# A change to a kernel

A Trainium2 kernel in raw Bass. Each change is traced through the code before it is run; then its result is given, and at the end why.

## The inputs

From the reference program:

~~~python
D_MODEL = 1024
BATCH = 1
SEQ = 256
DEPTH = 2
CONV_CH = 512
N_HEADS = 8
HEAD_DIM = 64
ATTN_CH = N_HEADS * HEAD_DIM
D_MIX = CONV_CH + ATTN_CH
D_IN = 2 * CONV_CH + 3 * ATTN_CH
CONV_K = 31
GRID_W = 64
WIN_R = 8
WIN_C = 16
Q_CB = 16
N_CB = GRID_W // Q_CB
BAND_C = Q_CB + WIN_C
D_FF = 2816
N_EXPERTS = 8
TOP_K = 2
D_FF_EXPERT = 3584
MOE_BLK = 128
N_DENSE = (DEPTH + 1) // 2
N_MOE = DEPTH // 2
D_PLE = 256
LN_EPS = 1e-5
DEEPNORM_ALPHA = (2.0 * DEPTH) ** 0.25
DEEPNORM_BETA = (8.0 * DEPTH) ** -0.25
CTX_LEN = 256
ATT_HEADS = 8
ATT_KV_HEADS = 2
ATT_HEAD_DIM = 64
ATT_WIDTH = ATT_HEADS * ATT_HEAD_DIM
KV_WIDTH = ATT_KV_HEADS * ATT_HEAD_DIM
WINDOW = 128
BLOCK = 128
ROPE_BASE = 10000.0
M_HEADS = 4
M_HEAD_DIM = 128
M_WIDTH = M_HEADS * M_HEAD_DIM
CONV_K_2 = 5
CHUNK = 128
N_DIR = 2
MIX_WIDTH = ATT_WIDTH + M_WIDTH
EPS = 1e-6
IN_COLS = 2 * ATT_WIDTH + 2 * KV_WIDTH + 5 * M_WIDTH + 2 * N_DIR * M_HEADS
_drawn_inputs = setup_inputs
def setup_inputs(seed=0):
    out = dict(first_inputs(seed))
    for name, value in second_inputs(seed + 1).items():
        if name != "x":
            out[name + "_2"] = value
    return out
def setup_inputs(seed=0):
    import zlib
    import numpy as np
    out = dict(_drawn_inputs(seed))
    spreads = {}
    factors = {'b_in': 4.811,
     'conv_b': 4.771,
     'conv_ln_g': 8.0,
     'conv_ln_b': 8.0,
     'rpb': 8.0,
     'ple_gate_b': 8.0,
     'b_ada_2': 5.401,
     'norm_g_2': 8.0,
     'conv_b_2': 176.654,
     'sink_2': 8.0,
     'head_g_2': 8.0,
     'final_g_2': 23.657}
    for name, (base, spread) in spreads.items():
        noise = np.random.default_rng([zlib.crc32(name.encode()), seed]).standard_normal(out[name].shape)
        drawn = base * np.exp(spread * noise) if base else spread * noise
        out[name] = __import__('jax').numpy.asarray(drawn.astype(out[name].dtype))
    for name, factor in factors.items():
        out[name] = (out[name] * factor).astype(out[name].dtype)
    return out
~~~

## The kernel

This version passes the check below. Parts that the changes do not touch are left out, as marked.

~~~python
from contextlib import ExitStack
import numpy as np
import concourse.bass as bass
from concourse import mybir
F32 = mybir.dt.float32
ALU = mybir.AluOpType
ACT = mybir.ActivationFunctionType
AX = mybir.AxisListType
P = 128
T = 256
TT = T // P
D = 1024
# ... lines 13 to 15 left out
CC = CONV_CH // P
# ... lines 17 to 29 left out
M_HEADS = 4
M_DH = 128
# ... lines 32 to 37 left out
GW = UC // KC
# ... lines 39 to 89 left out
        count, last = had.get(slot, (0, -1))
# ... lines 91 to 102 left out
    def all(self, name):
        a, n = self.at[name]
        return slice(a, a + n)
# ... lines 106 to 127 left out
PC, CN = param_columns(), const_columns()
def build(nc, weights, params, consts, x_t, ctx_t, p_t, rel, out):
    with ExitStack() as ctx:
        def sb(name, shape):
            return ctx.enter_context(nc.sbuf_tensor(name, shape, F32))
        ring = sb("ring", [P, SLOTS, UC])
        par = sb("par", [P, PC.n])
        con = sb("con", [P, CN.n])
# ... lines 136 to 140 left out
        ps = ctx.enter_context(nc.psum_tensor("ps", [P, 8, 512], F32))
# ... lines 142 to 154 left out
        cut = carver(small, 400)
# ... lines 156 to 164 left out
        gi, gf, lf, labs = cut(4, 8), cut(4, 8), cut(4, 8), cut(4, 8)
        cut = carver(work, WORK)
# ... lines 167 to 183 left out
        cut = carver(relb.rearrange("p a b c -> p (a b c)"), TT * HEADS * T)
        xg, little_y = cut(KC, SEL), cut(512)
        little_s, little_at = cut(2, COL), cut(2, COL)
        cut = carver(ple.rearrange("p a b -> p (a b)"), KC * T)
        sel_t, y_sb = cut(PAIRS + 1, T), cut(D)
        cut = carver(h_tok.rearrange("p a b -> p (a b)"), TT * D)
        pair_s, pair_a, pair_at, little_part = cut(2, GW), cut(2, GW), cut(2, GW), cut(512)
        cut = carver(work[:, GLU + 2 * UC:PROB - TT * HEADS * T], 1144)
        sel, gate_row = cut(TT, SEL), cut(T)
        cut = carver(work[:, TAIL:], WORK - TAIL)
# ... lines 194 to 198 left out
        cut = carver(work, WORK)
        xn = cut(KC, 2 * T)
        cqk = cut(2 * M_HEADS, 2 * T)
# ... lines 202 to 209 left out
        mv = cut(4, M_HEADS, M_DH + 1)
        mos, hs = cut(4, M_HEADS * M_DH), cut(4, M_HEADS * M_DH)
        state = cut(2 * M_HEADS, M_DH + 1)
        first_wqk, first_wqk_t, first_kw = cut(M_HEADS, P), cut(M_HEADS, P), cut(M_HEADS, P)
        std2, rstd2 = cut(2 * T), cut(2 * T)
        rope_t = std2[:, 0:T]
        prob2_flat = hs.rearrange("p a b -> p (a b)")
        pt2_flat = mos.rearrange("p a b -> p (a b)")
# ... lines 218 to 227 stand in the diff
        last_wqk, last_kw = (v.rearrange("p (a b) -> p a b", b=P) for v in (std2, rstd2))
        wqk, wqk_t, kw = (first_wqk, last_wqk), (first_wqk_t, last_wqk_t), (first_kw, last_kw)
        inter_s = (first_inter_s, last_inter_s)
        names = """weights_used inputs_loaded late_loaded rel_loaded rel_ready out_stored
# ... lines 232 to 234 left out
            mix_biased mix_added ple_copied ple_gate ple_out logits_out gate_exp chosen_out places_out
            crowded_out h_turned ffn_silu ffn_act res_added
            order_out res_ready moe_sel moe_sel_g xg_a xg_d selt_out grow_out
            pair_silu pair_act pair_at_out pair_y_a pair_y_d scattered
# ... lines 239 to 245 stand in the diff
            att_scored att_max att_exp att_prob att_turned att_out x_added
            pad_zeroed dve_order""".split()
        s = {n: ctx.enter_context(nc.semaphore(n)) for n in names}
        weights_in = [ctx.enter_context(nc.semaphore(f"weights_in{i}")) for i in range(MOE_SLOTS)]
        late_in = [ctx.enter_context(nc.semaphore(f"late_in{i}")) for i in range(3)]
        bank_full = [ctx.enter_context(nc.semaphore(f"bank_full{i}")) for i in range(8)]
# ... lines 252 to 256 left out
        ident, ones, zeros = con[:, CN.all("ident")], con[:, CN.all("ones")], con[:, CN.all("zeros")]
# ... lines 258 to 274 left out
            return [(l, i, qt) for i in range(CC) for qt in range(4 if l == 0 else 2)]
        def att_rounds(l):
            return len(att_pairs(l)) + 4
        ATT = {it: n + 1 for n, it in enumerate(att_pairs(0) + att_pairs(1))}
# ... lines 279 to 285 stand in the diff
        def scan_no(l, j, d):
            return 8 * l + 2 * j + d + 1
        def state_no(l, j, d):
            return 7 * l + 1 if j < 0 else 7 * l + 2 + 2 * j + d
        def key_no(l, j, d):
            return 6 * l + 2 * j + d + 1
        def has_rows(l, j, d):
            return l == 0 or ORDER[d][j] < TT
        ROW = {}
# ... lines 295 to 300 left out
        def _(eng):
# ... lines 302 to 305 left out
            def fill(key, bank, read_by):
                if readers[bank] is not None:
                    eng.wait_ge(*readers[bank])
                count[bank] += 1
                placed[key] = (bank, count[bank])
                readers[bank] = read_by
                return ps[:, bank, :]
# ... lines 313 to 320 left out
            def mm(o, lhs, rhs, start, stop, **kw):
                ins = eng.matmul(o, lhs, rhs, start=start, stop=stop, **kw)
                if release[0]:
                    ins.then_inc(s["weights_used"], int(release[0]))
                    release[0] = 0
                return ins
# ... lines 327 to 479 left out
            def moe():
                G = GROUPS_EXPERT
                order = moe_order()
# ... lines 483 to 585 left out
                def scatter(pair):
# ... lines 587 to 589 left out
                    for part in range(4):
                        b = (5, 6, 2, 3)[part] if final else 5 + part % 2
                        o = fill(("scatter", pair, part), b, (s["scattered"], 4 * pair + part + 1))
                        for f in range(2):
                            c = 2 * part + f
                            last = mm(o[:, f * T:f * T + T], y_sb[:, c * P:c * P + P], sel_t[:, pair, :], True, not final)
                            if final:
                                own = slice(64 * (c // 4), 64 * (c // 4) + 64)
# ... lines 598 to 654 left out
            def ffn():
# ... lines 656 to 662 left out
                for g in range(GROUPS_DENSE + 1):
                    if g < GROUPS_DENSE:
# ... lines 665 to 671 left out
                        for c in range(2):
                            features(w, c * P, ps[:, b + c, T:2 * T], xc, T).then_inc(bank_full[b + c], 1)
# ... lines 674 to 688 left out
            def block2_first(l):
                n_q = 2 * T if l == 0 else T
# ... lines 691 to 701 left out
                for c in range(CC + 1):
# ... lines 703 to 706 left out
                    mm(o[:, 0:T], con[:, CN.all("rot")], src, True, True).then_inc(bank_full[b], 1)
                for c in range(CC):
# ... lines 709 to 711 left out
                    features(w, (c % 2) * P, o[:, 0:n_q], xn, n_q).then_inc(bank_full[c], 1)
# ... lines 713 to 722 left out
            def feature_pieces(key, w, at, o, n, bank):
                return pieces(key, o[:, 0:n], lambda c: w[:, c * GW + at:c * GW + at + P], lambda c: xn[:, c, 0:n],
                              bank)
            def token_pieces(key, w, t, o, bank):
                return pieces(key, o[:, 0:GW], lambda c: xn[:, c, t * P:t * P + P], lambda c: w[:, c * GW:(c + 1) * GW],
                              bank)
            def block2_second(l):
                n_q = 2 * T if l == 0 else T
                for k, c in enumerate(CHUNKS2):
# ... lines 732 to 734 left out
                    yield from feature_pieces(("pre", l, c), w, (c % 2) * P, o, n_q if c < M_HEADS else 2 * T, k % 2)
                for u in range(2):
                    w = next_unit()
                    for t in range(4):
                        o = fill(("mv", l, u, t), t % 2, (s["mv_copied"], 8 * l + 4 * u + t + 1))
                        yield from token_pieces(("mv", l, u, t), w, t, o, t % 2)
            def block2_third(l):
                n_q = 2 * T if l == 0 else T
                q_tiles = 4 if l == 0 else 2
# ... lines 744 to 756 stand in the diff
                eng.wait_ge(s["vg_out"], 4 * (l + 1))
                for n in range(att_rounds(l)):
                    if 2 <= n < len(items) + 2:
# ... lines 760 to 762 left out
                        for half in range(2):
                            o = fill(("at",) + item + (half,), 5 + half, (s["att_turned"], 2 * k - 1 + half))
                            for kt in range(4 if item[2] < TT else 2):
# ... lines 766 to 779 left out
                    if 3 <= n < len(items) + 3:
# ... lines 781 to 787 left out
                        for kt in range(kts):
                            vt = kt if qt < TT else TT + kt
                            for half in range(2):
                                at = (2 * (k % 2) + half) * 2 * T + kt * P
                                last = mm(o2[DH * half:DH * half + DH, qt * P:qt * P + P],
                                          vtok[:, vt, DH * half:DH * half + DH], pt2_flat[:, at:at + P],
                                          kt == 0, kt == kts - 1)
                        if qt == (3 if l == 0 else 1):
                            last.then_inc(bank_full[b], 1)
                    yield
# ... lines 798 to 895 stand in the diff
            def mlstm_beside_projections(l):
                scan, rest = mlstm(l), block2_third(l)
                total = (32 if l == 0 else 16) - SCAN_START[l]
                now[0] = -1
                next(scan)
                for _ in range(SCAN_START[l]):
                    next(rest)
                for n in range(SCAN_YIELDS):
# ... lines 904 to 979 left out
        def tile(eng, *key):
            b, n = placed[key]
            eng.wait_ge(bank_full[b], n)
            return ps[:, b, :]
        @block.sync
        def _(eng):
            eng.dma_start(con[:, 0:CN.early], consts[:, 0:CN.early]).then_inc(s["inputs_loaded"], 16)
# ... lines 987 to 1020 left out
        def _(eng):
# ... lines 1022 to 1064 left out
            def block1_attention(l, filler):
                for i in range(HEADS + 4):
# ... lines 1067 to 1071 left out
                    if i < HEADS:
                        k = HEADS * l + i + 1
                        eng.wait_ge(s["nbr_max"], k)
                        for t in range(TT):
                            eng.activation(prob1[:, i % 3, t, :], prob1[:, i % 3, t, :], ACT.Exp,
                                           bias=rmax[:, i % 3, t:t + 1], accum_out=rsum[:, i % 3, t:t + 1])\
# ... lines 1078 to 1087 left out
            def ple_products(l):
# ... lines 1089 to 1092 left out
                for c in range(KC):
# ... lines 1094 to 1096 left out
                    eng.activation(sig_sb[:, c % 2, :], o[:, 0:T], ACT.Sigmoid,
                                   bias=par[:, PC(f"ple_gate_b{l}", c)]).then_inc(s["ple_gate"], 1)
# ... lines 1099 to 1106 left out
            def moe():
# ... lines 1108 to 1141 left out
                with eng.If(is_over != 0):
                    with eng.Fori(0, EXPERTS - 1) as it:
# ... lines 1144 to 1146 left out
                        eng.activation(gate_row, ps[:, 6, 0:T], ACT.Copy).then_inc(s["late_row_out"], 1)
                        for g in range(G):
# ... lines 1149 to 1152 left out
                            eng.activation(silu_sb[:, 0], ps[:, 4:6, 0:T], ACT.Silu).then_inc(s["late_silu"], 1)
            def ffn():
                for g in range(GROUPS_DENSE):
                    for c in range(2):
                        b = 4 + 2 * (g % 2) + c
                        eng.wait_ge(bank_full[b], before_ffn[b] + g // 2 + 1)
                        eng.activation(silu_sb[:, g % 2, c, :], ps[:, b, 0:T], ACT.Silu).then_inc(s["ffn_silu"], 1)
            def block2_first(l):
                n_q = 2 * T if l == 0 else T
# ... lines 1162 to 1168 left out
                for c in range(CC):
                    o = tile(eng, "az", l, c)
                    eng.activation(azs[:, c, 0:n_q], o[:, 0:n_q], ACT.Silu).then_inc(s["azs_out"], 1)
                eng.wait_ge(s["lf_abs"], l + 1)
                eng.activation(labs, labs, ACT.Exp, scale=-1.0).then_inc(s["lf_ln"], 1)
                eng.wait_ge(s["lf_ln"], 2 * l + 1)
                eng.activation(labs, labs, ACT.Ln, bias=con[:, CN("one")]).then_inc(s["lf_ln"], 1)
# ... lines 1176 to 1192 left out
            def block2_third(l):
                n_q = 2 * T if l == 0 else T
                q_tiles = 4 if l == 0 else 2
                for c in range(M_HEADS):
                    yield "mz", l, c
                    o = tile(eng, "mz", l, c)
                    eng.activation(mzs[:, c, 0:n_q], o[:, 0:n_q], ACT.Copy).then_inc(s["mz_copied"], 1)
                for u in range(2):
                    for t in range(q_tiles):
                        yield "mo", l, u, t
                        o = tile(eng, "mo", l, u, t)
                        eng.activation(mos[:, t, u * GW:(u + 1) * GW], o[:, 0:GW], ACT.Copy)\
                            .then_inc(s["mo_copied"], 1)
            def copies_until(copies, waiting, n):
                while waiting[0] is not None and finished[waiting[0]] < n:
                    waiting[0] = next(copies, None)
            def block2_attention(l):
                items = att_pairs(l)
                for n in range(att_rounds(l)):
# ... lines 1212 to 1220 left out
                    if n < len(items):
# ... lines 1222 to 1225 left out
                        for half in range(2):
                            bias = rmax[:, k % 4, half:half + 1]
# ... lines 1228 to 1234 left out
            def attention_beside_projections(l):
                attention, copies = block2_attention(l), block2_second(l)
                waiting = [next(copies)]
                for n in range(att_rounds(l)):
                    copies_until(copies, waiting, n)
                    next(attention)
                assert next(attention, "ended") == "ended"
                copies_until(copies, waiting, att_rounds(l))
            def mlstm(l):
                for k, c in enumerate(CHUNKS2):
                    eng.wait_ge(s["conv2_acc"], 8 * l + k + 1)
# ... lines 1246 to 1264 stand in the diff
                                n = 2 * half + h
                                ins = eng.activation(inter_s[d][:, n, :], o[:, h * 129:h * 129 + 129], ACT.Copy,
                                                     scale=wt[:, 0, 4 * d + n:4 * d + n + 1])
                        ins.then_inc(s["inter_scaled"], 1)
                    def turned(d):
# ... lines 1270 to 1296 stand in the diff
                    copies_until(copies, waiting, n)
                assert next(scan, "ended") == "ended"
                copies_until(copies, waiting, SCAN_YIELDS)
                q_tiles = 4 if l == 0 else 2
                eng.wait_ge(s["mo_copied"], 8 * l + 2 * q_tiles)
                eng.activation(mos[:, 0:q_tiles, :], mos[:, 0:q_tiles, :], ACT.Sigmoid).then_inc(s["mos_out"], 1)
                eng.wait_ge(s["mz_copied"], 4 * (l + 1))
                n_q = 2 * T if l == 0 else T
                eng.activation(mzs[:, :, 0:n_q], mzs[:, :, 0:n_q], ACT.Silu).then_inc(s["mzs_out"], 1)
            def mlstm_std(l):
                tiles = 4 if l == 0 else 2
                eng.wait_ge(s["mh_sumsq"], l + 1)
                n = tiles * M_HEADS
# ... lines 1310 to 1312 left out
            eng.dma_start(con[:, CN.early:], consts[:, CN.early:]).then_inc(s["late_loaded"], 16)
# ... lines 1314 to 1349 left out
        def _(eng):
            order = [0]
            conv_before = {}
            def link(ins):
                order[0] += 1
                ins.then_inc(s["dve_order"], 1)
                eng.wait_ge(s["dve_order"], order[0])
            def rows(v, a):
                return v.unsqueeze(1).broadcast_to([P, a, v.shape[1]])
# ... lines 1359 to 1391 left out
            def conv(l):
                eng.wait_ge(s["glu_out"], CC * (l + 1))
                first = order[0]
                for tap in range(CONV_K):
                    for j in range(CC):
                        w = par[:, PC(f"conv_w{l}", j * CONV_K + tap)]
                        src = glu[:, j, tap:tap + T]
                        if tap:
                            eng.wait_ge(s["dve_order"], first + (tap - 1) * CC + j + 1)
# ... lines 1401 to 1408 left out
                        else:
                            ins.then_inc(s["dve_order"], 1)
                            order[0] += 1
                eng.wait_ge(*source(f"conv{l}", 0))
                eng.wait_ge(s["dve_order"], order[0])
            def values(l):
                for j in range(2):
                    o = tile(eng, "v", l, j)
                    bias = rows(par[:, PC(f"b_v{l}", j * GW, GW)], TT)
                    eng.tensor_tensor(v1[:, :, j * GW:(j + 1) * GW], o.rearrange("p (a b) -> p a b", b=GW), bias,
                                      ALU.add).then_inc(s["v_out"], 1)
            def conditions(l):
                o = tile(eng, "mod", l)
                m = mod[:, l]
                bias = par[:, PC.all(f"b_ada{l}")].unsqueeze(2).broadcast_to([P, 3 * KC, 2])
# ... lines 1424 to 1452 left out
            def routing():
# ... lines 1454 to 1461 left out
                for t in range(TT):
                    other = logits[:, t, :].unsqueeze(1).broadcast_to([P, 8, 8])
                    own = logits[:, t, :].unsqueeze(2).broadcast_to([P, 8, 8])
# ... lines 1465 to 1481 left out
                eng.tensor_tensor(slot_of, in_order, rank_t, ALU.mult).then_inc(s["dve_order"], 1)
# ... lines 1483 to 1487 left out
            def by_tokens():
                first = con[:, CN.all("before")].rearrange("p (a b) -> p a b", b=8)
                more, equal = spread[:, 0], spread[:, 1]
                other, own = counts.unsqueeze(1).broadcast_to([P, 8, 8]), counts.unsqueeze(2).broadcast_to([P, 8, 8])
# ... lines 1492 to 1503 left out
            def choose():
                iota = con[:, CN.all("slot")]
                for t in range(TT):
                    pairs = sel[:, t, 0:PAIRS * P].rearrange("p (a b) -> p a b", b=P)
                    own = by_rank[:, t].unsqueeze(2)
# ... lines 1509 to 1516 left out
                for t in range(TT):
                    pairs, pairs_g = (v[:, t, 0:PAIRS * P].rearrange("p (a b) -> p a b", b=P) for v in (sel, sel_g))
                    own = by_rank[:, 2 + t].unsqueeze(2)
# ... lines 1520 to 1537 left out
            def moe():
# ... lines 1539 to 1549 left out
                for n in range(STEPS + 1):
# ... lines 1551 to 1556 left out
                    if i == 0:
# ... lines 1558 to 1565 left out
                        if c < CELLS:
                            v = silu_sb[:, c % 2]
                            eng.wait_ge(s["first_silu"], c + 1)
                            eng.tensor_tensor(v, v, rows(gate_row, 2), ALU.mult).then_inc(s["first_weighted"], 1)
# ... lines 1570 to 1597 left out
                with eng.If(is_over != 0):
                    eng.sem_inc(s["late_down"], 1)
                    eng.sem_inc(s["late_added"], 4)
                    with eng.Fori(0, EXPERTS - 1) as it:
# ... lines 1602 to 1605 left out
                        for g in range(G):
                            v = silu_sb[:, 0]
                            eng.wait_ge(s["late_silu"], G * it + (g + 1))
                            eng.tensor_tensor(v, v, rows(gate_row, 2), ALU.mult).then_inc(s["late_weighted"], 1)
                            eng.wait_ge(s["late_weighted"], G * it + (g + 1))
                            eng.tensor_tensor(act_sb[:, 0], v, ps[:, 4:6, T:2 * T], ALU.mult).then_inc(s["late_act"], 1)
                        eng.wait_ge(s["late_down"], G * it + (G + 1))
                        for b in range(4):
                            add(ps[:, b, :], b).then_inc(s["late_added"], 1)
# ... lines 1615 to 1627 left out
            def ffn():
                for g in range(GROUPS_DENSE):
                    for c in range(2):
                        eng.wait_ge(s["ffn_silu"], 2 * g + c + 1)
                        eng.tensor_tensor(act_sb[:, g % 2, c, :], silu_sb[:, g % 2, c, :],
                                          ps[:, 4 + 2 * (g % 2) + c, T:2 * T], ALU.mult).then_inc(s["ffn_act"], 1)
# ... lines 1634 to 1656 left out
            def gates2(l):
# ... lines 1658 to 1664 left out
                eng.scalar_tensor_tensor(out=labs, in0=gf, scalar=-1.0, in1=gf, op0=ALU.mult, op1=ALU.max)\
                    .then_inc(s["lf_abs"], 1)
            def conv2(l):
                for k in range(0, 2 * M_HEADS, 2):
# ... lines 1669 to 1672 left out
                    for tap in range(CONV_K2):
                        for c in (c2, c2 + 1):
# ... lines 1675 to 1680 left out
                            else:
                                eng.wait_ge(s["dve_order"], conv_before[c])
# ... lines 1683 to 1686 left out
                            else:
                                ins.then_inc(s["dve_order"], 1)
# ... lines 1689 to 1692 left out
            def rope(l):
                for c in range(CC + 1):
                    o = tile(eng, "rope", l, c)
                    v = aq[:, c, 0:T] if c < CC else ak[:, 0:T]
                    link(eng.tensor_tensor(rope_t, o[:, 0:T], con[:, CN.all("sin")], ALU.mult))
                    link(eng.tensor_tensor(v, v, con[:, CN.all("cos")], ALU.mult))
                    eng.tensor_tensor(v, v, rope_t, ALU.add).then_inc(s["rope_out"], 1)
                    eng.wait_ge(s["rope_out"], 5 * l + c + 1)
            def gate_sums(l):
# ... lines 1702 to 1709 stand in the diff
                for d in range(2):
# ... lines 1711 to 1762 stand in the diff
                    eng.wait_ge(s["decay_out"], ROW[l, j, d])
                    eng.scalar_tensor_tensor(out=wqk[d].rearrange("p a b -> p (a b)"), in0=o, scalar=SC,
                                             in1=decay[:, 4 * d:4 * d + 4, :].rearrange("p a b -> p (a b)"),
                                             op0=ALU.mult, op1=ALU.mult).then_inc(s["qk_weighted"], 1)
                def state_change(j, d):
                    if has_rows(l, j, d):
                        for half in range(2):
                            tile(eng, "inter", l, j, d, half)
                    for half in range(2):
                        o = tile(eng, "ds", l, j, d, half)
# ... lines 1773 to 1779 stand in the diff
                def output(j, d):
                    r = ROW[l, j, d]
                    t = ORDER[d][j]
# ... lines 1783 to 1796 stand in the diff
                    if j % 2 == 0:
                        eng.tensor_tensor(to, num[:, :, 0:M_DH], inv, ALU.mult).then_inc(s["mh_out"], 1)
                    else:
# ... lines 1800 to 1809 stand in the diff
                        keys(j, 1)
                    if row_work:
# ... lines 1812 to 1818 stand in the diff
                        output(j, 0)
                        output(j, 1)
            def mlstm_post(l):
                tiles = 4 if l == 0 else 2
                n = tiles * M_HEADS
                h2 = hs[:, 0:tiles, :].rearrange("p a b -> p (a b)")
                o2 = mos[:, 0:tiles, :].rearrange("p a b -> p (a b)")
                h3 = hs[:, 0:tiles, :].rearrange("p a (b c) -> p (a b) c", c=M_DH)
# ... lines 1827 to 1830 left out
                eng.tensor_reduce(rms_s[:, 0:n], o3, AX.X, ALU.add).then_inc(s["mh_sumsq"], 1)
# ... lines 1832 to 1887 left out
            def attention_beside_conv(l):
                attention, conv = block2_attention(l), conv2(l)
                waiting = next(conv)
                for n in range(att_rounds(l)):
                    next(attention)
                    for _ in range(2):
                        if waiting is not None and (waiting[0] == "more" or finished[waiting] + 2 <= n):
                            waiting = next(conv, None)
# ... lines 1896 to 1954 left out
def weight_units(a):
# ... lines 1956 to 1995 left out
    A = 512
    at = dict(aq=0, ak=A, av=A + 128, az=A + 256, mq=2 * A + 256, mk=3 * A + 256, mv=4 * A + 256, mo=5 * A + 256,
              mz=6 * A + 256, mi=7 * A + 256, mf=7 * A + 264)
    def pairs(base, i):
        return [(base + i * DH, base + i * DH + DH), (base + (i + 4) * DH, base + (i + 4) * DH + DH)]
    for l in range(DEPTH):
# ... lines 2002 to 2015 left out
        rows = [wo[r[0]:r[1]] for i in range(CC) for r in pairs(0, i)] + [wo[A:]]
        whole(np.concatenate(rows, axis=0))
# ... lines 2018 to 2043 left out
def const_tile():
# ... lines 2045 to 2060 left out
    tok = np.arange(T)
# ... lines 2062 to 2111 left out
~~~

## The check

Each version is built for the chip and then run in the instruction-level simulator with its race detector on. The run must end, and the outputs must be finite and agree with the reference within bounds. A version can fail by a data race, a semaphore race, a deadlock, NaN or inf, wrong values, a read of memory that it has not written, or a refusal by the build. The simulator fills memory that was never written with NaN and refuses most reads of bytes that still belong to an earlier tile.

## Change 1, to the kernel above

~~~diff
--- before.py
+++ after.py
@@ -218,10 +218,10 @@
         last_inter_s = cut(M_HEADS, M_DH + 1)
         cs_b, cs_t, cum_a = cut(4, 8), cut(4, 8), cut(4, 8)
         m_run, m_end, m_row, nm_row, c_max, a_max = (cut(8) for _ in range(6))
-        ex, wt = cut(4, 8), cut(4, 8)
+        ex, wt_pair = cut(4, 8), cut(2, 4, 8)
         den, rms_s, rms_i = cut(M_HEADS), cut(4 * M_HEADS), cut(4 * M_HEADS)
         cut = carver(work[:, pre_at:pre_at + 8 * 2 * SEG2], 8 * 2 * SEG2)
-        adiag, amask, decay = cut(8, P), cut(8, P), cut(8, P)
+        amask, decay = cut(8, P), cut(8, P)
         num, first_inter_s = cut(M_HEADS, M_DH + 1), cut(M_HEADS, M_DH + 1)
         cut = carver(work[:, aq_at:aq_at + 2560], 2560)
         k_tok, last_wqk_t = cut(4, M_HEADS * P), cut(M_HEADS, P)
@@ -239,7 +239,7 @@
             first_silu first_weighted first_act first_added little_copied little_silu little_act little_added
             late_gates late_row late_row_out late_h late_silu late_weighted late_act late_down late_added
             pre_copied vg_out mv_copied aqk_copied azs_out mzs_out mos_out conv2_acc cqk_out rope_out
-            lf_abs lf_ln lf_out cum_out adiag_out decay_masked stats_out stats_exp decay_out
+            lf_abs lf_ln lf_out cum_out row_masked stats_out stats_exp decay_out
             qk_weighted qk_turned keys_turned keys_weighted inter_scaled state_out mh_num mh_out
             mz_copied mo_copied
             mh_sumsq mh_std mh_normed mh_mixed
@@ -279,7 +279,7 @@
         def share(n, rounds, total):
             return (n + 1) * total // rounds - n * total // rounds
         finished = {}
-        SCAN_YIELDS, SCAN_START = 4 * 6, {0: 7, 1: 6}
+        SCAN_YIELDS, SCAN_START = 4 * 6, {0: 4, 1: 4}
         ORDER = ([2, 3, 0, 1], [3, 2, 1, 0])
         def step_no(l, j):
             return 4 * l + j + 1
@@ -744,13 +744,14 @@
                 for c in range(M_HEADS):
                     if c % 2 == 0:
                         w = next_unit()
-                    o = fill(("mz", l, c), 6 + c % 2, (s["mz_copied"], 4 * l + c + 1))
-                    yield from feature_pieces(("mz", l, c), w, (c % 2) * P, o, n_q, 6 + c % 2)
+                    b = 7 if c else 6
+                    o = fill(("mz", l, c), b, (s["mz_copied"], 4 * l + c + 1))
+                    yield from feature_pieces(("mz", l, c), w, (c % 2) * P, o, n_q, b)
                 for u in range(2):
                     w = next_unit()
                     for t in range(q_tiles):
-                        o = fill(("mo", l, u, t), 6 + t % 2, (s["mo_copied"], 8 * l + q_tiles * u + t + 1))
-                        yield from token_pieces(("mo", l, u, t), w, t, o, 6 + t % 2)
+                        o = fill(("mo", l, u, t), 7, (s["mo_copied"], 8 * l + q_tiles * u + t + 1))
+                        yield from token_pieces(("mo", l, u, t), w, t, o, 7)
             def block2_attention(l):
                 items = att_pairs(l)
                 eng.wait_ge(s["rope_out"], 5 * (l + 1))
@@ -798,98 +799,104 @@
             def attention_beside_projections(l):
                 attention, rest = block2_attention(l), block2_second(l)
                 rounds, total = att_rounds(l), 48 if l == 0 else 40
+                gate_sums(l)
                 for n in range(rounds):
                     now[0] = n
                     next(attention)
                     for _ in range(share(n, rounds, total)):
                         next(rest)
                 assert next(attention, "ended") == "ended" and next(rest, "ended") == "ended"
-            def mlstm(l):
+            def gate_sums(l):
                 eng.wait_ge(s["lf_out"], l + 1)
-                o = fill(("cum", l), 0, (s["cum_out"], l + 1))
+                o = fill(("cum", l), 2, (s["cum_out"], l + 1))
                 mm(o[:, 0:16], con[:, CN.all("tri_f")], lf[:, :, 0:4], True, True)
                 mm(o[:, 16:32], con[:, CN.all("tri_b")], lf[:, :, 4:8], True, True)
                 mm(o[:, 32:64], ones, lf[:, :, :].rearrange("p a b -> p (a b)"), True, True)\
-                    .then_inc(bank_full[0], 1)
-                yield
-                def decay_rows(j):
-                    k = step_no(l, j)
-                    eng.wait_ge(s["adiag_out"], k)
-                    for half in range(2):
-                        o = fill(("arow", l, j, half), half, (s["decay_masked"], k))
-                        mm(o, ones, adiag[:, 4 * half:4 * half + 4, :].rearrange("p a b -> p (a b)"), True, True)\
-                            .then_inc(bank_full[half], 1)
+                    .then_inc(bank_full[2], 1)
+            def mlstm(l):
+                def decay_rows(j, d):
+                    o = fill(("arow", l, j, d), 0, (s["row_masked"], scan_no(l, j, d)))
+                    for h in range(M_HEADS):
+                        own = cum_a[:, ORDER[d][j], 4 * d + h:4 * d + h + 1].broadcast_to([P, P])
+                        last = mm(o[:, h * P:h * P + P], own, ident, True, True)
+                    last.then_inc(bank_full[0], 1)
                 def inter(j, d):
                     t = ORDER[d][j]
                     eng.wait_ge(s["state_out"], state_no(l, j - 1, d))
                     for half in range(2):
-                        o = fill(("inter", l, j, d, half), 4 + half, (s["inter_scaled"], ROW[l, j, d]))
+                        o = fill(("inter", l, j, d, half), 5 + half, (s["inter_scaled"], ROW[l, j, d]))
                         for h in range(2):
                             last = mm(o[:, h * 129:h * 129 + 129], cqk[:, 2 * half + h, t * P:t * P + P],
                                       state[:, 4 * d + 2 * half + h, :], True, True)
-                        last.then_inc(bank_full[4 + half], 1)
+                        last.then_inc(bank_full[5 + half], 1)
                 def intra(j, d):
                     t = ORDER[d][j]
                     eng.wait_ge(s["qk_turned"], ROW[l, j, d])
                     for half in range(2):
-                        o = fill(("intra", l, j, d, half), 4 + half, (s["mh_num"], ROW[l, j, d]))
+                        o = fill(("intra", l, j, d, half), 5 + half, (s["mh_num"], ROW[l, j, d]))
                         for h in range(2):
                             last = mm(o[:, h * 129:h * 129 + 129], wqk_t[d][:, 2 * half + h, :],
                                       mv[:, t, 2 * half + h, :], True, True)
-                        last.then_inc(bank_full[4 + half], 1)
+                        last.then_inc(bank_full[5 + half], 1)
                 def state_change(j, d):
                     t = ORDER[d][j]
                     eng.wait_ge(s["keys_weighted"], key_no(l, j, d))
                     for half in range(2):
-                        o = fill(("ds", l, j, d, half), half, (s["state_out"], state_no(l, j, d)))
+                        o = fill(("ds", l, j, d, half), 1 + half, (s["state_out"], state_no(l, j, d)))
                         for h in range(2):
                             last = mm(o[:, h * 129:h * 129 + 129], kw[d][:, 2 * half + h, :],
                                       mv[:, t, 2 * half + h, :], True, True)
-                        last.then_inc(bank_full[half], 1)
+                        last.then_inc(bank_full[1 + half], 1)
+                def scores(j, d):
+                    tok = slice(ORDER[d][j] * P, ORDER[d][j] * P + P)
+                    o = fill(("sc", l, j, d), 3 + d, (s["qk_weighted"], ROW[l, j, d]))
+                    for h in range(M_HEADS):
+                        last = mm(o[:, h * P:h * P + P], cqk[:, h, tok], cqk[:, M_HEADS + h, tok], True, True)
+                    last.then_inc(bank_full[3 + d], 1)
                 def turned_weights(j, d):
                     eng.wait_ge(s["qk_weighted"], ROW[l, j, d])
-                    o = fill(("wt", l, j, d), 2 + d, (s["qk_turned"], ROW[l, j, d]))
+                    o = fill(("wt", l, j, d), 3 + d, (s["qk_turned"], ROW[l, j, d]))
                     for h in range(M_HEADS):
                         last = eng.transpose(o[:, h * P:h * P + P], wqk[d][:, h, :], ident)
-                    last.then_inc(bank_full[2 + d], 1)
+                    last.then_inc(bank_full[3 + d], 1)
+                eng.wait_ge(s["cum_out"], l + 2 + l)
+                decay_rows(0, 0)
+                decay_rows(0, 1)
+                yield
                 eng.wait_ge(s["cqk_out"], 8 * l + M_HEADS)
                 for t in range(4):
-                    o = fill(("kt", l, t), 2 + t, (s["keys_turned"], 4 * l + t + 1))
+                    o = fill(("kt", l, t), 1 + t, (s["keys_turned"], 4 * l + t + 1))
                     for h in range(M_HEADS):
                         last = eng.transpose(o[:, h * P:h * P + P], cqk[:, M_HEADS + h, t * P:t * P + P], ident)
-                    last.then_inc(bank_full[2 + t], 1)
-                decay_rows(0)
+                    last.then_inc(bank_full[1 + t], 1)
                 eng.wait_ge(s["cqk_out"], 8 * (l + 1))
                 eng.wait_ge(s["mv_copied"], 8 * (l + 1))
                 for j in range(4):
                     rows = has_rows(l, j, 0)
                     if rows:
-                        for d in range(2):
-                            tok = slice(ORDER[d][j] * P, ORDER[d][j] * P + P)
-                            o = fill(("sc", l, j, d), 2 + d, (s["qk_weighted"], ROW[l, j, d]))
-                            for h in range(M_HEADS):
-                                last = mm(o[:, h * P:h * P + P], cqk[:, h, tok], cqk[:, M_HEADS + h, tok], True, True)
-                            last.then_inc(bank_full[2 + d], 1)
+                        scores(j, 0)
+                        scores(j, 1)
                         inter(j, 0)
-                    yield
-                    if rows:
-                        inter(j, 1)
                     yield
                     if j < 3:
                         state_change(j, 0)
                     if rows:
-                        turned_weights(j, 0)
+                        inter(j, 1)
                     yield
                     if rows:
+                        turned_weights(j, 0)
                         turned_weights(j, 1)
+                    if j < 3:
+                        decay_rows(j + 1, 0)
                     yield
                     if j < 3:
-                        state_change(j, 1)
+                        decay_rows(j + 1, 1)
+                    yield
                     if rows:
                         intra(j, 0)
                     yield
                     if j < 3:
-                        decay_rows(j + 1)
+                        state_change(j, 1)
                     if rows:
                         intra(j, 1)
                     yield
@@ -1246,19 +1253,28 @@
                     n = T if l == 1 and c < M_HEADS else 2 * T
                     eng.activation(cqk[:, c, 0:n], cqk[:, c, 0:n], ACT.Silu, bias=par[:, PC(f"conv_b2{l}", c)])\
                         .then_inc(s["cqk_out"], 1)
+                yield
                 for t in range(4):
                     o = tile(eng, "kt", l, t)
                     eng.activation(k_tok[:, t, :], o, ACT.Copy).then_inc(s["keys_turned"], 1)
+                def decays(j):
+                    eng.wait_ge(s["stats_out"], step_no(l, j))
+                    eng.activation(wt_pair[:, j % 2], ex, ACT.Exp).then_inc(s["stats_exp"], 1)
+                    if has_rows(l, j, 0):
+                        for d in range(2):
+                            for h in range(M_HEADS):
+                                n = 4 * d + h
+                                ins = eng.activation(decay[:, n, :], amask[:, n, :], ACT.Exp, bias=nm_row[:, n:n + 1])
+                            ins.then_inc(s["decay_out"], 1)
+                decays(0)
                 for j in range(4):
-                    k = step_no(l, j)
                     rows = has_rows(l, j, 0)
-                    eng.wait_ge(s["stats_out"], k)
-                    eng.activation(wt, ex, ACT.Exp).then_inc(s["stats_exp"], 1)
-                    eng.wait_ge(s["stats_exp"], k)
+                    wt = wt_pair[:, j % 2]
                     def inter(d):
                         r = ROW[l, j, d]
                         if r > 2:
                             eng.wait_ge(s["mh_num"], r - 2)
+                        eng.wait_ge(s["stats_exp"], step_no(l, j))
                         for half in range(2):
                             o = tile(eng, "inter", l, j, d, half)
                             for h in range(2):
@@ -1270,27 +1286,24 @@
                         o = tile(eng, "wt", l, j, d)
                         eng.activation(wqk_t[d].rearrange("p a b -> p (a b)"), o, ACT.Copy).then_inc(s["qk_turned"], 1)
                     if rows:
-                        for d in range(2):
-                            for h in range(M_HEADS):
-                                n = 4 * d + h
-                                ins = eng.activation(decay[:, n, :], amask[:, n, :], ACT.Exp, bias=nm_row[:, n:n + 1])
-                            ins.then_inc(s["decay_out"], 1)
                         inter(0)
                     yield
                     if rows:
                         inter(1)
                     yield
-                    yield
                     if rows:
                         turned(0)
+                        turned(1)
                     yield
-                    if rows:
-                        turned(1)
+                    yield
+                    if j < 3:
+                        decays(j + 1)
                     yield
                     yield
             def mlstm_beside_projections(l):
                 scan, copies = mlstm(l), block2_third(l)
                 waiting = [next(copies)]
+                next(scan)
                 copies_until(copies, waiting, 0)
                 for n in range(SCAN_YIELDS):
                     next(scan)
@@ -1702,8 +1715,6 @@
                 eng.wait_ge(s["lf_ln"], 2 * (l + 1))
                 eng.scalar_tensor_tensor(out=lf, in0=gf, scalar=0.0, in1=labs, op0=ALU.min, op1=ALU.subtract)\
                     .then_inc(s["lf_out"], 1)
-            def mlstm(l):
-                SC = M_DH ** -0.5
                 eng.memset(m_run, NEG)
                 eng.memset(state, 0.0).then_inc(s["state_out"], 1)
                 o = tile(eng, "cum", l)
@@ -1711,52 +1722,42 @@
                     b = o[:, 16 * d:16 * d + 16].rearrange("p (a b) -> p a b", b=4)
                     eng.tensor_copy(cs_b[:, :, 4 * d:4 * d + 4], b)
                 eng.tensor_copy(cs_t, o[:, 32:64].rearrange("p (a b) -> p a b", b=8)).then_inc(s["cum_out"], 1)
-                eng.wait_ge(s["cum_out"], l + 1)
+                eng.wait_ge(s["cum_out"], l + 1 + l)
+                eng.tensor_tensor(cum_a, gi, cs_b, ALU.subtract).then_inc(s["cum_out"], 1)
+                eng.wait_ge(s["cum_out"], l + 2 + l)
                 eng.wait_ge(s["state_out"], state_no(l, -1, 0))
-                link(eng.tensor_tensor(cum_a, gi, cs_b, ALU.subtract))
-                def diagonals(j):
+            def mlstm(l):
+                SC = M_DH ** -0.5
+                def statistics(j):
+                    ts = [ORDER[d][j] for d in range(2)]
                     for d in range(2):
                         n = slice(4 * d, 4 * d + 4)
-                        ins = eng.tensor_tensor(adiag[:, n, :], rows(ident, 4),
-                                                cum_a[:, ORDER[d][j], n].unsqueeze(2).broadcast_to([P, 4, P]),
-                                                ALU.mult)
-                    ins.then_inc(s["adiag_out"], 1)
-                def statistics(j):
-                    k = step_no(l, j)
-                    ts = [ORDER[d][j] for d in range(2)]
-                    tile(eng, "arow", l, j, 0)
-                    tile(eng, "arow", l, j, 1)
-                    arow = ps[:, 0:2, :].rearrange("p a (b c) -> p (a b) c", c=P)
-                    eng.tensor_reduce(a_max, arow, AX.X, ALU.max).then_inc(s["dve_order"], 1)
-                    order[0] += 1
-                    for d in range(2):
-                        n = slice(4 * d, 4 * d + 4)
-                        ins = eng.tensor_tensor(amask[:, n, :], arow[:, n, :],
-                                                rows(con[:, CN.all("mask_b" if d else "mask_f")], 4), ALU.add)
-                    ins.then_inc(s["decay_masked"], 1)
-                    eng.wait_ge(s["decay_masked"], k)
-                    eng.wait_ge(s["dve_order"], order[0])
+                        arow = tile(eng, "arow", l, j, d).rearrange("p (a b) -> p a b", b=P)
+                        eng.tensor_reduce(a_max[:, n], arow, AX.X, ALU.max)
+                        eng.tensor_tensor(amask[:, n, :], arow, rows(con[:, CN.all("mask_b" if d else "mask_f")], 4),
+                                          ALU.add).then_inc(s["row_masked"], 1)
+                    eng.wait_ge(s["row_masked"], scan_no(l, j, 1))
                     link(eng.tensor_reduce(c_max, amask, AX.X, ALU.max))
                     eng.tensor_tensor(m_row, m_run, c_max, ALU.max)
                     link(eng.tensor_tensor(m_end, m_run, a_max, ALU.max))
                     eng.tensor_tensor(ex[:, 0, :], m_run, m_row, ALU.subtract)
-                    ins = eng.tensor_tensor(ex[:, 1, :], m_run, m_end, ALU.subtract)
+                    eng.tensor_tensor(ex[:, 1, :], m_run, m_end, ALU.subtract)
                     for d in range(2):
                         n = slice(4 * d, 4 * d + 4)
                         eng.tensor_tensor(ex[:, 2, n], cum_a[:, ts[d], n], m_end[:, n], ALU.subtract)
-                        ins = eng.scalar_tensor_tensor(out=ex[:, 3, n], in0=cs_b[:, ts[d], n], scalar=-1.0,
-                                                       in1=m_row[:, n], op0=ALU.mult, op1=ALU.subtract)
+                        eng.scalar_tensor_tensor(out=ex[:, 3, n], in0=cs_b[:, ts[d], n], scalar=-1.0,
+                                                 in1=m_row[:, n], op0=ALU.mult, op1=ALU.subtract)
                     link(eng.tensor_scalar(nm_row, m_row, -1.0, None, ALU.mult))
                     for d in range(2):
                         n = slice(4 * d, 4 * d + 4)
                         ins = eng.tensor_tensor(m_run[:, n], cs_t[:, ts[d], n], m_end[:, n], ALU.add)
                     ins.then_inc(s["stats_out"], 1)
-                    eng.wait_ge(s["stats_out"], k)
+                    eng.wait_ge(s["stats_out"], step_no(l, j))
                 def keys(j, d):
                     eng.wait_ge(s["keys_turned"], 4 * l + ORDER[d][j] + 1)
                     for h in range(M_HEADS):
                         ins = eng.tensor_scalar(kw[d][:, h, :], k_tok[:, ORDER[d][j], h * P:h * P + P],
-                                                wt[:, 2, 4 * d + h:4 * d + h + 1], SC, ALU.mult, ALU.mult)
+                                                wt_pair[:, j % 2, 2, 4 * d + h:4 * d + h + 1], SC, ALU.mult, ALU.mult)
                     ins.then_inc(s["keys_weighted"], 1)
                 def weights(j, d):
                     o = tile(eng, "sc", l, j, d)
@@ -1773,7 +1774,7 @@
                         for h in range(2):
                             n = 4 * d + 2 * half + h
                             ins = eng.scalar_tensor_tensor(out=state[:, n, :], in0=state[:, n, :],
-                                                           scalar=wt[:, 1, n:n + 1],
+                                                           scalar=wt_pair[:, j % 2, 1, n:n + 1],
                                                            in1=o[:, h * 129:h * 129 + 129],
                                                            op0=ALU.mult, op1=ALU.add)
                     ins.then_inc(s["state_out"], 1)
@@ -1783,14 +1784,14 @@
                     tile(eng, "intra", l, j, d, 0)
                     tile(eng, "intra", l, j, d, 1)
                     eng.wait_ge(s["inter_scaled"], r)
-                    eng.tensor_tensor(num.rearrange("p (a b) c -> p a (b c)", b=2), ps[:, 4:6, 0:258],
+                    eng.tensor_tensor(num.rearrange("p (a b) c -> p a (b c)", b=2), ps[:, 5:7, 0:258],
                                       inter_s[d].rearrange("p (a b) c -> p a (b c)", b=2), ALU.add)\
                         .then_inc(s["mh_num"], 1)
                     eng.wait_ge(s["mh_num"], r)
                     last_col = num[:, :, M_DH]
                     link(eng.scalar_tensor_tensor(out=den, in0=last_col, scalar=-1.0, in1=last_col,
                                                   op0=ALU.mult, op1=ALU.max))
-                    link(eng.tensor_tensor(den, den, wt[:, 3, 4 * d:4 * d + 4], ALU.max))
+                    link(eng.tensor_tensor(den, den, wt_pair[:, j % 2, 3, 4 * d:4 * d + 4], ALU.max))
                     link(eng.reciprocal(den, den))
                     inv = den.unsqueeze(2).broadcast_to([P, M_HEADS, M_DH])
                     to = hs[:, t, :].rearrange("p (a b) -> p a b", b=M_DH)
@@ -1800,10 +1801,9 @@
                         link(eng.tensor_tensor(num[:, :, 0:M_DH], num[:, :, 0:M_DH], inv, ALU.mult))
                         eng.tensor_tensor(to, to, num[:, :, 0:M_DH], ALU.add).then_inc(s["mh_out"], 1)
                     eng.wait_ge(s["mh_out"], r)
-                diagonals(0)
+                statistics(0)
                 for j in range(4):
                     row_work = has_rows(l, j, 0)
-                    statistics(j)
                     eng.wait_ge(s["stats_exp"], step_no(l, j))
                     if j < 3:
                         keys(j, 0)
@@ -1812,7 +1812,7 @@
                         weights(j, 0)
                         weights(j, 1)
                     if j < 3:
-                        diagonals(j + 1)
+                        statistics(j + 1)
                         state_change(j, 0)
                         state_change(j, 1)
                     if row_work:
~~~

### Trace

1. Hunks in order.
 - `wt` becomes `wt_pair` (2 x 32 floats); `adiag` is removed.
 - `row_masked` replaces `adiag_out`/`decay_masked`. `SCAN_START` goes from {7, 6} to {4, 4}.
 - PE `block2_third`: mz c=0 stays in bank 6; mz 1..3 and every mo tile go to bank 7.
 - PE `gate_sums`: "cum" moves to bank 2, ahead of attention.
 - PE `mlstm`: rows in bank 0, ds in 1/2, scores and turns in 3/4, inter/intra in 5/6, with a new yield order.
 - ACT: an extra yield, then `decays(j)`, both turns at once, and `next(scan)` before the round loop.
 - DVE: the cum reads and `cum_a` move into `gate_sums`; `cum_out` now gets two increments per layer; `statistics(j + 1)` runs inside step j.

2. Space. The pre region loses 1024 floats. The `work` carver gains 32 floats (128 bytes). `WORK` is in left-out lines, so the total cannot be formed; the growth is small.

3. Row product. `own` is `cum_a[:, t, n:n+1].broadcast_to([P, P])` as lhsT, with `ident` as rhs. out[m, n] = sum over k of cum_a[k]*ident[k, n] = cum_a[n]. This is the row that the diagonal product gave. Output is 4 x 128 = 512 fp32, one bank. Each matmul has start=True on its own columns and nothing accumulates later, so cleared bits do no harm. Values are right.

4. `wt_pair` reuse. `decays(j+1)` writes slot (j+1)%2, last read on DVE in step j-1, by `output(j-1, 1)` where that step has rows. ACT waits `stats_out` for j+1, which DVE increments after that step's reads. `ex` is rewritten by `statistics(j+1)` only after DVE's `stats_exp` wait for j. `nm_row` and `amask` are rewritten after `weights(j, 1)`, and line 1762 region waits `decay_out`/`ROW`. `decay` is rewritten after `stats_out`, itself after the weights. No overlap here.

5. `row_masked` counts. Each layer adds 8; `scan_no(l,j,d)` = 8l+2j+d+1. At l=0, row (0,1) waits 1, and `statistics(0)` waits 2. At l=1 the last wait is 16. The counts agree.

6. `cum_out` counts. Layer 0: reads increment to 1, `cum_a` to 2. Layer 1: 3, then 4. DVE waits `l+1+l` = 1, 3 and `l+2+l` = 2, 4. The bank 2 reader is still `(s["cum_out"], l + 1)`: 1 in layer 0, but 2 in layer 1, already met by layer 0. So this reader wait does not hold the next fill of bank 2 in layer 1 for DVE's reads. In `mlstm` PE waits 4 before "kt" reaches bank 2, which orders that one. Whether attention's score tiles use bank 2 stands in left-out lines. If they do, a PE write may meet DVE's read there. This remains a possible data race in layer 1.

7. Can bank 6 be shared between mz 0 and "inter"? Yield totals give the pieces per tile. Layer 0: 8 pre + 8 mv tiles make 48; 4 mz + 8 mo make 32. So pre/mz take 4 pieces and mv/mo take 2. Layer 1: 4 short pre (2 each) + 4 pre + 8 mv = 8+16+16 = 40, which fits. With `SCAN_START` = 4, mz 0 is complete before round 0, and `copies_until(copies, waiting, 0)` has ACT copy it (finished = -1). PE's inter fill waits `mz_copied` 1. That closes.

8. Does one bank for the remaining projection tiles leave PE and ACT free of a cycle? From mz 2 on, every projection tile's fill of bank 7 waits for ACT's copy of the previous tile. ACT copies a tile only when `finished[waiting[0]] < n`, after `next(scan)` of round n. So a tile finished in PE round n is copied in ACT round n+1, after that round's scan work. Formerly tiles alternated between banks 6 and 7, so a fill waited on a tile two back.

9. Layer 0 rounds: total = 32 - 4 = 28 over 24 rounds, spread by `share`. The body of the PE loop is left out; the sibling `attention_beside_projections` shows scan first, then `range(share(...))` pieces. Pieces from round 0: mz1 0-3, mz2 4-7, mz3 8-11, mo(0,0) 12-13, mo(0,1) 14-15, mo(0,2) 16-17, mo(0,3) 18-19, mo(1,0) 20-21.
 - First trips: rounds 0..4 take one each; round 5 takes 5, 6. mz1 finishes in round 3, mz2's fill is in round 4. ACT round 4 is `decays(1)`, which needs DVE's `statistics(1)`, which needs PE scan rounds up to 3. It can proceed and copy mz1.
 - Round 11: 12*28//24 = 14, 11*28//24 = 12, pieces 12 and 13. The fill needs mz3, finished in round 10; ACT round 11 has no scan wait. Fine.
 - Round 17: 18*28//24 = 21, 17*28//24 = 19, pieces 19 and 20. Piece 19 ends mo(0,3); piece 20 begins with the fill for mo(1,0), in the same round and the same bank 7.

10. Follow round 17. PE's fill waits `mo_copied` >= 4 (8*0 + 4*0 + 3 + 1). `finished` for mo(0,3) is 17, so ACT's `copies_until(..., 17)` stops before it (17 < 17 is false). ACT then runs `next(scan)` for round 18. With six yields per step, round 18 is step j=3, segment 0: `inter(0)`, whose `tile(eng, "inter", 0, 3, 0, half)` waits for banks 5/6 to be filled by PE's scan round 18. PE issues that only after round 17's pieces, where it is stopped. PE waits for ACT's copy and ACT waits for PE's inter product. `has_rows(0, 3, 0)` is true in layer 0, so the wait exists. DVE cannot help: only ACT increments `mo_copied`.

11. Last trips: round 23 takes 26, 27; its fill needs the tile finished in round 22, with an empty ACT segment. Layer 1: 12 pieces over 24 rounds, at most one per round, so a finish and a fill never share a round. The cycle belongs to layer 0.

12. Remaining scan order. PE `state_change(j, 1)` waits `state_out` of (j,0), and DVE does that change before needing (j,1). `intra(j, 1)` waits `mh_num` of `output(j, 0)`, which follows both state changes. PE issues ds(j,1) before intra(j,1). No further cycle.

13. Weighing: the stop in layer 0, round 17 would be met on every schedule, given the spreading by `share`. The layer 1 reader count of bank 2 comes later and depends on unseen banks. The forecast is a deadlock, with a data race as the second candidate.

Verdict before the run: it deadlocks (chance of passing: 9 in 100).

### Result

The version deadlocked.

~~~text
DeadlockException: Deadlock detected!
simulate(): machine quiescent with 45 timeline(s) still parked — deadlock:
  core 0 I-13254: parked on SemWait { wait: SyncWait { sync_type: semaphore, id: 100, ant_name: Some("weights_used"), wait_mode: sem_ge_imm, wait_value: Some(446), wait_reg: None }, receive_overhead_ns: 0 }
  core 0 I-14851: parked on SemWait { wait: SyncWait { sync_type: semaphore, id: 235, ant_name: Some("bank_full5"), wait_mode: sem_ge_imm, wait_value: Some(107), wait_reg: None }, receive_overhead_ns: 8 }
  core 0 I-17604: parked on SemWait { wait: SyncWait { sync_type: semaphore, id: 233, ant_name: Some("bank_full3"), wait_mode: sem_ge_imm, wait_value: Some(69), wait_reg: None }, receive_overhead_ns: 11 }
  core 0 I-18316: parked on SemWait { wait: SyncWait { sync_type: semaphore, id: 96, ant_name: Some("barrier_Pool_Activation_PE_DVE_SP_gather"), wait_mode: sem_ge_imm, wait_value: Some(4), wait_reg: None }, receive_overhead_ns: 8 }
  core 0 I-9173: parked on SemWait { wait: SyncWait { sync_type: semaphore, id: 201, ant_name: Some("mo_copied"), wait_mode: sem_ge_imm, wait_value: Some(4), wait_reg: None }, receive_overhead_ns: 29 }
[cut]
~~~

## Trying a fix

Step 10 found it: PE's I-9173 waits for mo_copied 4, while the parked bank_full5 >= 107 fits ACT's inter tile. The message is cut. ACT must copy in the finishing round, since no bank is spare. Step 6's stale cum_out count is mended too.

~~~diff
--- before.py
+++ after.py
@@ -809,5 +809,5 @@
             def gate_sums(l):
                 eng.wait_ge(s["lf_out"], l + 1)
-                o = fill(("cum", l), 2, (s["cum_out"], l + 1))
+                o = fill(("cum", l), 2, (s["cum_out"], 2 * l + 1))
                 mm(o[:, 0:16], con[:, CN.all("tri_f")], lf[:, :, 0:4], True, True)
                 mm(o[:, 16:32], con[:, CN.all("tri_b")], lf[:, :, 4:8], True, True)
@@ -1308,5 +1308,5 @@
                 for n in range(SCAN_YIELDS):
                     next(scan)
-                    copies_until(copies, waiting, n)
+                    copies_until(copies, waiting, n + 1)
                 assert next(scan, "ended") == "ended"
                 copies_until(copies, waiting, SCAN_YIELDS)
~~~

ACT's round 17 scan segment is empty, so it copies mo(0,3) before asking for round 18's inter tile, and PE's fill passes. Earlier copies wait only for pieces that PE issues in the same round. The cum count becomes 1 and 3, as DVE's own waits have it. The risk is a race that the deadlock hid; passing is likelier. Chance of passing: 77 in 100.

The patched version passed the check.

The run confirms that the layer 0 ring is gone; the patched version was not run on a chip. The `n + 1` line cures the fault. It gives up ACT's freedom to do its next round's scan work before it waits for a tile that PE finishes in this round. Giving layer 0 a `SCAN_START` of 8 would leave one piece per round, so by the same counts copying in the finishing round is not the only way out; that was not run. The need of the `2 * l + 1` hunk is not proven.

## Why change 1 failed

The rule comes from the code: a wait needs an increment that is not queued behind that wait. Before the change the mo tiles alternated over banks 6 and 7, so a fill waited on a tile two back. The cut of layer 0's `SCAN_START` from 7 to 4 has a share in it: with 7, 25 pieces go over 24 rounds, and only round 23 takes two, both of the last tile. A chip would hang too; the Trainium skill, under debugging hangs, names unsatisfiable semaphore waits as a cause (not run).

The trace in hindsight. The forecast was right. Step 10 decided it, on the counts of steps 8 and 9, and the parked waits agree.

Steps 9 and 10, and the fix with them, assumed from the sibling function that the scan runs first and `share` spreads the pieces, since that PE loop is left out; the message supports the spreading.

Step 6's doubt about bank 2 was right in its count: the reader `(s["cum_out"], l + 1)` is 2 in layer 1, already reached in layer 0. The patched version waits for 3 there. The deadlock stopped the failing version in layer 0, so its run does not show whether the old count would have raced. The left-out attention fills would decide it, together with the left-out order in which DVE calls `rope` and `gate_sums`, since PE's attention waits for `rope_out` first.

To carry over. When tiles that rotated over two PSUM banks are put in one, check for each fill that the copying engine frees the previous tile before it waits on anything that the producer issues after that fill. A round in which the producer finishes one tile and fills the next is the first place to look.
